# A change to a kernel

A Trainium2 kernel in raw Bass. Each change is traced through the code before it is run; then its result is given, and at the end why.

## The inputs

From the reference program:

~~~python
D_MODEL = 2048
BATCH = 1
SEQ = 256
DEPTH = 2
GRID_W = 64
CTX_LEN = 256
HEAD_DIM = 128
AXIS_DIM = HEAD_DIM // 2
N_Q_HEADS = 8
N_KV_HEADS = 2
ATTN_W = N_Q_HEADS * HEAD_DIM
KV_W = N_KV_HEADS * HEAD_DIM
CONV_W = D_MODEL - ATTN_W
SHORT_K = 3
KV_LO = ATTN_W
KV_HI = ATTN_W + 2 * KV_W
EVEN_IN_W = KV_HI + 3 * CONV_W
HYENA_W = D_MODEL
FILTER_BANDS = 16
FILTER_EMB = 1 + 2 * FILTER_BANDS
FILTER_HIDDEN = 64
FILTER_MOD_SHIFT = 0.05
D_FF = 4 * D_MODEL
ROPE_THETA = 10000.0
Q_BLOCK = 128
EPS = 1e-6
N_EVEN = (DEPTH + 1) // 2
N_ODD = DEPTH // 2
LAST_CTX_READ = ((DEPTH - 1) // 2) * 2
kernel_name = 'hybrid_gqa_shortconv_hyena_dit'
~~~

The reference program's inputs, by name, type and shape:

~~~text
x: float32 [1, 256, 2048]
c: float32 [1, 2048]
ctx: float32 [1, 256, 2048]
c_ctx: float32 [2048]
mod_w: float32 [2, 2048, 12288]
mod_b: float32 [2, 12288]
norm_mix_g: float32 [2, 2048]
norm_ffn_g: float32 [2, 2048]
ffn_w1: float32 [2, 2048, 8192]
ffn_w2: float32 [2, 8192, 2048]
ev_w_in: float32 [1, 2048, 4608]
ev_q_norm: float32 [1, 128]
ev_k_norm: float32 [1, 128]
ev_conv_w: float32 [1, 3, 1024]
ev_w_out: float32 [1, 2048, 2048]
od_w_in: float32 [1, 2048, 6144]
od_conv_w: float32 [1, 3, 6144]
od_conv_b: float32 [1, 6144]
od_f_w1: float32 [1, 33, 64]
od_f_b1: float32 [1, 64]
od_f_freq: float32 [1, 64]
od_f_w2: float32 [1, 64, 64]
od_f_b2: float32 [1, 64]
od_f_w3: float32 [1, 64, 4096]
od_f_decay: float32 [1, 4096]
od_skip: float32 [1, 2048]
od_w_out: float32 [1, 2048, 2048]
final_g: float32 [2048]
~~~

## The kernel

This version passes the check below. Parts that the changes do not touch are left out, as marked.

~~~python
import math
from contextlib import ExitStack
import concourse.bass as bass
import numpy as np
from concourse import mybir
ALU = mybir.AluOpType
ACT = mybir.ActivationFunctionType
AX = mybir.AxisListType
F32 = mybir.dt.float32
F32R = mybir.dt.float32r
ds = bass.ds
P = 128
D_MODEL = 2048
T = 256
NCH = D_MODEL // P
HEAD_DIM = 128
N_Q = 8
N_KV = 2
ATTN_W = N_Q * HEAD_DIM
KV_W = N_KV * HEAD_DIM
CONV_W = D_MODEL - ATTN_W
KV_HI = ATTN_W + 2 * KV_W
# ... lines 23 to 27 left out
EPS = 1e-6
SCALE = HEAD_DIM ** -0.5
NF = 2 * T
TWO_PI = 2 * math.pi
U_KV = 0
U_Q = 1
U_CONV = 3
# ... lines 35 to 41 left out
START_COLS = (4, 0, 5, 1, 6, 2, 7, 3)
MU_ATTN = 3
# ... lines 44 to 49 stand in the diff
def share(n, units, mods):
    return [(c // 8, c % 8) for c in range(n * mods * 8 // units, (n + 1) * mods * 8 // units)]
# ... lines 52 to 58 stand in the diff
TAB = {}
NTAB = 0
for _name, _n in (("ident", 128), ("ones", 128), ("pick", 2)):
    TAB[_name] = (NTAB, _n)
# ... lines 63 to 69 stand in the diff
class Steps:
    def __init__(self, eng, sem):
        self.eng, self.sem, self.base, self.n = eng, sem, 0, 0
    def done(self, ins):
        ins.then_inc(self.sem, 1)
        self.n += 1
        return self.base + self.n
    def wait(self, mark):
        self.eng.wait_ge(self.sem, mark)
    def last(self):
        return self.base + self.n
    def loop(self, count, per, start=0):
        return _StepsLoop(self, count, per, start)
class _StepsLoop:
    def __init__(self, steps, count, per, start):
        self.s, self.count, self.per, self.start = steps, count, per, start
# ... lines 86 to 90 left out
        s.base, s.n = (i - self.start) * self.per + self.base0 if self.start else i * self.per + self.base0, 0
# ... lines 92 to 97 left out
        s.base, s.n = self.base0 + self.count * self.per, 0
        return r
def kernel_body(nc, x_in, ctx_in, vec_in, tab_in, fwd_in, rope_in, inv_in, small_in, fw3_in, decay_in,
                    mod_first, mod_rest, ffn_w1, ffn_w2, ev_w_in, ev_w_out, od_w_in, od_w_out, out):
    stack = ExitStack()
    with stack:
        def sb(name, shape, dt=F32):
            return stack.enter_context(nc.sbuf_tensor(name, shape, dt))
        def sem(name):
            return stack.enter_context(nc.semaphore(name))
        with ExitStack() as early:
            early_a = early.enter_context(nc.sbuf_tensor("early_a", [P, NCH, 2 * T], F32))
            early_b = early.enter_context(nc.sbuf_tensor("early_b", [P, NCH, 2 * T], F32))
            decay = early.enter_context(nc.sbuf_tensor("decay", [P, 2, D_MODEL], F32))
            fw3 = early.enter_context(nc.sbuf_tensor("fw3", [P, 2, D_MODEL], F32))
        act_a = sb("act_a", [P, NCH, 2 * T], F32R)
        act_b = sb("act_b", [P, NCH, 2 * T], F32R)
        w_hi = sb("w_hi", [P, 2, 4 * 512], F32R)
        w_lo = sb("w_lo", [P, 2, 4 * 512], F32R)
# ... lines 117 to 123 left out
        late = sb("late", [P, 1024])
# ... lines 125 to 130 left out
        worked = sb("worked", [P, 4, T])
        sq_sum = sb("sq_sum", [P, T])
        rstd = sb("rstd", [P, T])
        scr = sb("scr", [P, SCR])
        acc4 = stack.enter_context(nc.psum_tensor("acc", [P, 4, 512], F32))
        aux4 = stack.enter_context(nc.psum_tensor("aux", [P, 4, 512], F32))
        acc, aux = ([four[:, i, :] for i in range(4)] for four in (acc4, aux4))
        BANKS = (acc4, aux4)
        NORM_BANKS = {2: acc, 3: acc, 4: acc, 5: acc}
        k_dram = nc.dram_tensor("k_freq", [4, P, 4, 512], F32, kind="Internal").ap()
        def v_(name, a=0, n=None):
            o, m = VEC[name]
            return vec[:, o + a:o + a + (m if n is None else n)]
        ident = tab[:, 0:128]
        ones = tab[:, 128:256]
        pick = tab[:, 256:258]
        fwd_first = early_b[:, 12:14, :]
# ... lines 148 to 154 stand in the diff
        ctx_raw = scr[:, 0:4096].rearrange("p (k t) -> p k t", k=NCH)
        f_sum = scr[:, 4096:5120].rearrange("p (t c) -> p t c", t=2)
        f_dif = scr[:, 5120:6144].rearrange("p (t c) -> p t c", t=2)
# ... lines 158 to 163 left out
        qT = scr[:, 0:2048].rearrange("p (h t) -> p h t", h=N_Q)
        kT = scr[:, 2048:3072].rearrange("p (g s) -> p g s", g=N_KV)
# ... lines 166 to 174 stand in the diff
            spare = (4096, 6144) if early else (2048, 3072)
# ... lines 176 to 183 stand in the diff
        yf = scr[:, 4096:6144].rearrange("p (r c) -> p r c", r=4)
        kf = scr[:, 6144:7168].rearrange("p (i c) -> p i c", i=2)
        stat = sb("stat", [P, 6, 24])
        hstat = sb("hstat", [P, 8])
# ... lines 188 to 204 left out
        rope_landed = sem("rope_landed")
# ... lines 206 to 208 left out
        hi_done = sem("hi_done")
        lo_done = sem("lo_done")
        hi_used = sem("hi_used")
        ws_free = sem("ws_free")
        psum_full = sem("psum_full")
# ... lines 214 to 221 stand in the diff
        m_pair = sem("m_pair")
        silu_full = sem("silu_full")
# ... lines 224 to 235 left out
        ms_full = sem("ms_full")
        var_ready = sem("var_ready")
        root_ready = sem("root_ready")
# ... lines 239 to 243 left out
        normed = sem("normed")
# ... lines 245 to 252 left out
        filt_made = sem("filt_made")
        kf_full = sem("kf_full")
# ... lines 255 to 270 stand in the diff
        p_ready = sem("p_ready")
        pt_full = sem("pt_full")
# ... lines 273 to 284 left out
        block = stack.enter_context(nc.Block())
        @block.sync
        def _(sp):
# ... lines 288 to 295 left out
            def mod_tiles(tiles, slots):
                for mu, i in tiles:
                    if isinstance(mu, int) and mu == 0 and i < 4:
                        if i == 0:
                            sp.wait_ge(filt_made, 8)
                        elif i == 1:
                            for stored in k_stored[0:2]:
                                sp.wait_ge(stored, 64)
                        elif i == 2:
                            sp.wait_ge(kf_full, 16)
                        else:
                            sp.wait_ge(row_turned, START)
                    elif isinstance(mu, int) and mu == MU_F1 and i < 4:
                        sp.wait_ge(m_steps, MU_F1 * 8)
                    elif slots is NARROW:
                        sp.wait_ge(m_steps, mu * 8 + (i - 1))
                    else:
# ... lines 313 to 319 stand in the diff
                    else:
                        sp.wait_ge(lo_done, (u - 1) * 4 + (kg + 1))
                    sp.dma_start(w_raw[:, kg, :].rearrange("p (c n) -> p c n", c=4),
# ... lines 323 to 329 stand in the diff
                return [(mu + m, i) for m, i in tiles]
            def mod_block(u, first=False):
# ... lines 332 to 342 left out
            mod_block(1)
            sp.dma_start(ctx_raw, ctx_in).then_inc(ctx_landed, 16)
# ... lines 345 to 352 stand in the diff
                sp.wait_ge(lo_done, (U_CONV - 1) * 4 + (kg + 1))
# ... lines 354 to 361 stand in the diff
            mod_tiles(mix_mods(0)[0:4], WIDE)
            for n in range(1, 10):
                if n < 6:
                    w, col = ev_w_in, n // 3 * 512 + (KV_HI + (2 * CONV_W, 0, CONV_W)[n % 3])
                else:
                    w, col = ev_w_out, n * 512 - 3072
                unit(U_CONV + n, w, 0, col, mix_mods(n), mix_mods(n - 1))
            def mlp_mods(q, u, w_row, w2_row, mu, count, before):
                for n in range(8):
                    w, row, col = (ffn_w1, w_row, q * 2048) if n < 4 else (ffn_w2, q * 2048 + w2_row, 0)
# ... lines 372 to 395 left out
            for n in range(4):
                sp.wait_ge(out_ready, 4 * n + 4)
                sp.dma_start(out[:, 4 * n:4 * n + 4, :], scr[:, 1024 * n:1024 * n + 1024]
                             .rearrange("p (k t) -> p k t", k=4)).then_inc(out_stored, 16)
# ... lines 400 to 414 stand in the diff
                        pe.wait_ge(psum_free, u * 4 + (ft - 3))
                for kg in range(4):
                    pe.wait_ge(hi_done, u * 4 + (kg + 1))
                    if ready is not None and not opening:
                        s, base, per = ready
                        pe.wait_ge(s, base + per * 4 * (kg + 1))
# ... lines 421 to 460 left out
            def gemm_wide(u, rhs, ready, banks, opening=False):
# ... lines 462 to 466 left out
                for kg in range(4):
# ... lines 468 to 475 left out
                    else:
                        if ready is not None:
                            pe.wait_ge(s, base + per * 4 * (kg + 1))
                        for ft in range(4):
                            if kg == 0:
                                pe.wait_ge(psum_free, u * 4 + (ft - 7))
                            for kc in range(4):
                                mm = high(kg, ft, kc)
                    mm.then_inc(hi_used, 1)
                    pe.wait_ge(lo_done, u * 4 + (kg + 1))
                    for ft in range(4):
# ... lines 487 to 490 left out
                        if kg == 3:
# ... lines 492 to 497 stand in the diff
                    mm = pe.matmul(bank[:, a + tt:a + tt + 1], sq_sum[:, tt * P:tt * P + P], ones[:, 0:1],
                                   start=True, stop=True)
                mm.then_inc(ms_full, 1)
            def norm_spread(n, out_):
                pe.wait_ge(diag_ready, n + 1)
                pe.matmul(out_, ones, sq_sum[:, :], start=True, stop=True).then_inc(bc_full, 1)
# ... lines 504 to 560 left out
            for u in range(1, START):
# ... lines 562 to 589 left out
                if u == 2:
                    pe.wait_ge(mc_ready, 2)
# ... lines 592 to 631 stand in the diff
                    pe.wait_ge(exp_done, i - 1)
                pe.matmul(aux[i % 2][:, :], qT[:, h, qt * P:qt * P + P], kT[:, h // 4, :],
# ... lines 634 to 641 left out
            def mix(h):
# ... lines 643 to 645 left out
                for kc in range(4):
# ... lines 647 to 660 stand in the diff
            mix(N_Q - 1)
# ... lines 662 to 666 left out
            pe.wait_ge(psum_free, 4 * (U_EVOUT + 2))
            gemm(U_EVOUT + 3, act_b, first=True, closing=True, banks=aux)
            norm(2)
            def mlp(q, u, n_in, v, opening=False, closing=False):
                for n in range(7 if closing else 8):
                    gemm_wide(u + n, *((act_a, (normed, n_in, 1)) if n < 4 else (act_b, (b_made, v, 1))),
                              banks=BANKS[n % 2], opening=opening and n == 0)
# ... lines 674 to 722 left out
        def _(dve):
            own = Steps(dve, dve_s)
            TT, TS, STT = dve.tensor_tensor, dve.tensor_scalar, dve.scalar_tensor_tensor
            def lo(u, kg, first=False):
                dve.wait_ge(hi_done, u * 4 + (kg + 1))
                if not first:
                    if kg == 1:
                        dve.wait_ge(psum_full, u * 4)
                    else:
                        dve.wait_ge(ws_free, u * 3 + (0, 0, 1, 2)[kg])
                TT(w_lo[:, kg % 2, :], w_raw[:, kg, :], w_hi[:, kg % 2, :].bitcast(F32), ALU.subtract)\
                    .then_inc(lo_done, 1)
            def mod_tiles(tiles, slots):
                for mu, i in tiles:
                    dve.wait_ge(m_landed[i % 4], mu * 32 + 16 * (i // 4 + 1))
                    raw = slots[i % 4]
                    STT(out=raw, in0=raw, scalar=1.0, in1=wide[:, i % 2 * 1024:i % 2 * 1024 + 1024], op0=ALU.mult,
                        op1=ALU.mult, accum_out=m_part[:, i:i + 1]).then_inc(m_steps, 1)
                    if i == 7:
                        dve.wait_ge(m_steps, mu * 8 + 8)
                        TT(m_part[:, 8:12], m_part[:, 0:8:2], m_part[:, 1:8:2], ALU.add).then_inc(m_pair, 1)
                        dve.wait_ge(m_pair, mu + 1)
                        TT(mv[:, ds(mu * 4 + 32, 4)], m_part[:, 8:12],
                           vec[:, ds(mu * 4 + (VEC["mod_b"][0] + 32), 4)], ALU.add).then_inc(mv_ready, 1)
            def body(u, fetched, post=None, mod=None, tiles=EIGHT, mid=None, last=False, slots=WIDE, closing=False):
                tiles = [] if mod is None else [(mod + m, i) for m, i in tiles]
                part = [tiles[len(tiles) * i // 4:len(tiles) * (i + 1) // 4] for i in range(4)]
                mod_tiles(part[0], slots)
                lo(u, 2)
                if mid:
                    mid()
                mod_tiles(part[1], slots)
                lo(u, 3)
                mod_tiles(part[2], slots)
                if not last:
                    lo(u + 1, 0)
                mod_tiles(part[3], slots)
                fetched()
                if not last and not closing:
                    lo(u + 1, 1)
                if post:
                    post()
            def fetch(u, ft, dst):
                dve.wait_ge(psum_full, u * 4 + (ft + 1))
                dve.tensor_copy(dst, acc[ft][:, 0:T]).then_inc(psum_free, 1)
# ... lines 768 to 817 left out
            def closing_residual(u, m, gate, xu, step, banks=acc):
                def add(i):
                    dve.wait_ge(sq_act, xu * 4 + (33 + i))
                    dve.wait_ge(sq_steps, step + i)
                    TT(sq_sum[:, :], sq_sum[:, :], worked[:, i, :], ALU.add).then_inc(sq_steps, 1)
                for ft in range(4):
                    dve.wait_ge(psum_full, u * 4 + (ft + 1))
                    xc = x[:, m * 4 + ft, :]
                    STT(out=xc, in0=banks[ft][:, 0:T], scalar=mv[:, m * 4 + gate + ft:m * 4 + gate + ft + 1], in1=xc,
                        op0=ALU.mult, op1=ALU.add).then_inc(psum_free, 1)
# ... lines 828 to 845 stand in the diff
            def modulate(base, items, n_rstd, between=None):
                dve.wait_ge(rstd_ready, n_rstd)
                for i in range(len(items) + 2):
                    if i < len(items):
                        src, r, g, _, dst, k = items[i]
                        if i >= 4:
                            dve.wait_ge(normed, base + i - 3)
                        STT(out=center(i % 4), in0=src[:, k, :], scalar=g[:, k:k + 1], in1=r[:, :],
                            op0=ALU.mult, op1=ALU.mult).then_inc(xn_ready, 1)
                    if i >= 2:
                        _, _, _, shift, dst, k = items[i - 2]
                        dve.wait_ge(nrm_hi, base + i - 1)
# ... lines 858 to 933 left out
            lo(0, 1, True)
# ... lines 935 to 987 stand in the diff
                own.wait(own.done(dve.reciprocal(hstat[:, 6 + p:7 + p], hstat[:, 4 + p:5 + p])))
                TS(prob[:, p, :], prob[:, p, :], hstat[:, 6 + p:7 + p], None, ALU.mult).then_inc(p_ready, 1)
# ... lines 990 to 993 left out
            for i in range(2 * N_Q):
# ... lines 995 to 1002 stand in the diff
            head_low(N_Q - 2)
# ... lines 1004 to 1152 left out
            for n in range(4):
                dve.wait_ge(scaled_ready, 4 * n + 4)
                four = scr[:, 1024 * n:1024 * n + 1024].rearrange("p (k t) -> p k t", k=4)
                TT(four, four, rstd[:, :].unsqueeze(1).to_broadcast([P, 4, T]), ALU.mult).then_inc(out_ready, 4)
        @block.scalar
        def _(act):
            own = Steps(act, act_s)
            def f(out_, in_, func, **kw):
                return act.activation(out_, in_, func, **kw)
            def hi(u, kg, first=False):
                act.wait_ge(landed[kg], u * 16 + (16 * START + 16))
                if not first:
                    act.wait_ge(hi_used, u * 4 + (kg - 1))
                    act.wait_ge(lo_done, u * 4 + (kg - 1))
                f(w_hi[:, kg % 2, :], w_raw[:, kg, :], ACT.Copy).then_inc(hi_done, 1)
# ... lines 1168 to 1174 stand in the diff
                hi(u, 3)
                if late_mid:
                    late_mid()
                if not last:
# ... lines 1179 to 1184 stand in the diff
                    evac()
                if closing and not last:
                    hi(u + 1, 1)
            def high(dst, val):
                for ft in range(4):
                    act.wait_ge(b_val, val + (ft + 1))
                    f(act_b[:, dst(ft), 0:T], worked[:, ft, :], ACT.Copy).then_inc(b_hi, 1)
            def squares(u, m):
                for ft in range(4):
                    act.wait_ge(psum_free, u * 4 + (ft + 1))
# ... lines 1195 to 1286 left out
            row_copy(7)
            spectrum_out(3, (2, 3))
# ... lines 1289 to 1314 stand in the diff
                act.wait_ge(pt_full, i + 1)
                if h >= 2:
# ... lines 1317 to 1319 left out
            def head_high(h):
                act.wait_ge(o_full, h + 1)
# ... lines 1322 to 1327 stand in the diff
                    head_high((i - 5) // 2)
            copy_turned(2 * N_Q - 2)
# ... lines 1330 to 1332 left out
            act.dma_start(late[:, :], inv_in).then_inc(inv_landed, 16)
            act.dma_start(scr[:, 1024:2048], fwd_in).then_inc(inv_landed, 16)
# ... lines 1335 to 1358 left out
            def turned(j):
                for tt in range(2):
                    act.wait_ge(ut_full, j * 2 + (tt + 1))
                    f(uT[:, tt, :], aux[tt][:, :], ACT.Copy).then_inc(ut_ready, 1)
            def hyena(j, first=False):
                for n in range(3):
                    body(j * 3 + (U_D + n), mid=None if n or first else (lambda: y_high(j - 1)),
                         late_mid=(lambda: turned(j)) if n == 2 else None)
# ... lines 1367 to 1381 left out
                mlp(q, q * 8 + U_F1, 88, q * 16 + 80)
            mlp(3, 24 + U_F1, 88, 128, closing=True, last=True)
# ... lines 1384 to 1389 stand in the diff
    t_norm = (t / f4(T - 1)).astype(f4)
    bands = np.arange(1, BANDS + 1, dtype=f4)
# ... lines 1392 to 1400 left out
    axis = HEAD_DIM // 2
    freq = (1.0 / (f4(10000.0) ** (np.arange(0, axis, 2, dtype=f4) / f4(axis)))).astype(f4)
    n = np.arange(T)
# ... lines 1404 to 1410 stand in the diff
        for half in range(2):
# ... lines 1412 to 1423 stand in the diff
    g = {k: np.asarray(v) for k, v in inputs.items()}
    feats_t, minus_t, minus_back, tab, fwd, inv, rope = constants()
    def chunked(a):
        return np.ascontiguousarray(a.reshape(T, NCH, P).transpose(2, 1, 0))
    def columns(a):
        return a.reshape(-1, P).T
    vec = np.zeros((P, NVEC), np.float32)
# ... lines 1431 to 1437 stand in the diff
        vec[:, VEC[name][0]:VEC[name][0] + VEC[name][1]] = a
    for name in ("f_b1", "f_freq", "f_b2"):
        vec[0:FHID, VEC[name][0]] = g["od_" + name].reshape(-1)
    for tt in range(2):
        vec[:, VEC["minus_t"][0] + 2 * tt] = minus_t[tt * P:tt * P + P]
        vec[:, VEC["minus_t"][0] + 2 * tt + 1] = minus_back[tt * P:tt * P + P]
    small = np.zeros((FHID, 4 * T), np.float32)
# ... lines 1445 to 1450 stand in the diff
        "fw3_in": g["od_f_w3"][0].reshape(FHID, 2, D_MODEL),
        "decay_in": np.broadcast_to(g["od_f_decay"].reshape(1, 2, D_MODEL), (P, 2, D_MODEL)),
# ... lines 1453 to 1467 left out
~~~

## The check

Each version is built for the chip and then run in the instruction-level simulator with its race detector on. The run must end, and the outputs must be finite and agree with the reference within bounds. A version can fail by a data race, a semaphore race, a deadlock, NaN or inf, wrong values, a read of memory that it has not written, or a refusal by the build. The simulator fills memory that was never written with NaN and refuses most reads of bytes that still belong to an earlier tile.

## Change 1, to the kernel above

~~~diff
--- before.py
+++ after.py
@@ -44,6 +44,7 @@
 MU_MIX = 4
 MU_F0 = 12
 LOW_F0 = 36
+ATTN_TILES = (3, 5, 7, 8, 9, 11, 13, 15)
 MU_D = 32
 MU_F1 = 36
 EIGHT = [(0, i) for i in range(8)]
@@ -52,7 +53,7 @@
 VEC = {}
 NVEC = 0
 for _name, _n in (("c", 16), ("c_ctx", 16), ("mod_b", 192), ("mix_g", 32), ("ffn_g", 32), ("final_g", 16),
-                  ("q_norm", 1), ("k_norm", 1), ("ev_conv", 24), ("od_conv", 144), ("od_conv_b", 48),
+                  ("ev_conv", 24), ("od_conv", 144), ("od_conv_b", 48),
                   ("skip", 16), ("f_b1", 1), ("f_freq", 1), ("f_b2", 1), ("minus_t", 4)):
     VEC[_name] = (NVEC, _n)
     NVEC += _n
@@ -63,7 +64,6 @@
     NTAB += _n
 SCR = 7168
 NORM_STEPS = (17, 34, 51, 119, 136, 204)
-ROT_INDEX = {0: 0, 2: 1, 3: 2, 4: 3, 5: 4}
 TWO_PI_PARTS = (6.28125, 0.0019350051879882812, 3.0199159795074593e-07)
 ROUND = 1.5 * 2.0 ** 23
 PI_IN = 3.1415925
@@ -148,7 +148,6 @@
         sq_early = early_b[:, 14:16, :].rearrange("p k (h t) -> p (k h) t", h=2)
         fwd = scr[:, 1024:2048].rearrange("p (t f) -> p t f", t=2)
         inv = late[:, :].rearrange("p (r t) -> p r t", r=4)
-        rope = late
         fh = late[0:FHID, 0:2 * T].rearrange("p (i t) -> p i t", i=2)
         feats = late[0:FEMB, 2 * T:3 * T + FHID]
         fw2 = late[0:FHID, 3 * T + FHID:3 * T + 2 * FHID]
@@ -166,9 +165,14 @@
         vtok = scr[:, 3072:4096].rearrange("p (g k d) -> p g k d", g=N_KV, k=4)
         prob = scr[:, 4096:5120].rearrange("p (i s) -> p i s", i=2)
         probT = scr[:, 5120:7168].rearrange("p (i k t) -> p i k t", i=2, k=4)
-        vT = scr[:, 5120:6144].rearrange("p (g s) -> p g s", g=N_KV)
-        hsq = scr[:, 4096:5120].rearrange("p (i s) -> p i s", i=2)
-        diag = scr[:, 6144:7168].rearrange("p (i s) -> p i s", i=2)
+        cos_q, sin_q, g_q, g_k = late[:, 0:2 * P], late[:, 2 * P:4 * P], late[:, 4 * P:6 * P], late[:, 6 * P:8 * P]
+        cos_k, sin_k = scr[:, 5120:5120 + 2 * P], scr[:, 5120 + 2 * P:5120 + 4 * P]
+        upper = early_b[:, 8:16, :].rearrange("p k t -> p (k t)")
+        k_tok = upper[:, 0:1024].rearrange("p (b n) -> p b n", b=4)
+        k_tmp = upper[:, 1024:1536].rearrange("p (b n) -> p b n", b=2)
+        sq_dump = upper[:, 1536:2560].rearrange("p (i d) -> p i d", i=8)
+        q_tok = upper[:, 2560:3584].rearrange("p (b n) -> p b n", b=2)
+        q_tmp = upper[:, 3584:4096]
         c_blk = scr[:, 4096:5120].rearrange("p (f t) -> p f t", f=4)
         y_blk = scr[:, 5120:6144].rearrange("p (f t) -> p f t", f=4)
         def m_slots(early):
@@ -176,8 +180,6 @@
             return [m_raw[:, 0, :], m_raw[:, 1, :]] + [scr[:, a:a + 1024] for a in spare]
         EARLY, WIDE = m_slots(True), m_slots(False)
         NARROW = [m_raw[:, i % 2, :] for i in range(4)]
-        def pair(n):
-            return kT[:, :, n * T:n * T + T] if n < 2 else qT[:, 2 * n - 4:2 * n - 2, :]
         u_blk = scr[:, 0:1024].rearrange("p (f t) -> p f t", f=4)
         x0_blk = scr[:, 2048:3072].rearrange("p (f t) -> p f t", f=4)
         uT = scr[:, 3072:4096].rearrange("p (t c) -> p t c", t=2)
@@ -214,8 +216,6 @@
         psum_free = sem("psum_free")
         low_copied = sem("low_copied")
         x_done = sem("x_done")
-        ctx_full = sem("ctx_full")
-        ctx_free = sem("ctx_free")
         dve_s = sem("dve_s")
         act_s = sem("act_s")
         m_steps = sem("m_steps")
@@ -255,16 +255,14 @@
         kout_ready = sem("kout_ready")
         k_stored = [sem(f"k_stored{i}") for i in range(4)]
         hsq_ready = sem("hsq_ready")
-        hsum_full = sem("hsum_full")
         hvar_ready = sem("hvar_ready")
         hroot_ready = sem("hroot_ready")
-        hdiag_ready = sem("hdiag_ready")
-        hbc_full = sem("hbc_full")
-        hn_ready = sem("hn_ready")
-        rot_full = sem("rot_full")
-        head_ready = sem("head_ready")
-        vt_full = sem("vt_full")
-        vt_ready = sem("vt_ready")
+        k_ready = sem("k_ready")
+        kt_full = sem("kt_full")
+        kt_copied = sem("kt_copied")
+        q_ready = sem("q_ready")
+        qt_full = sem("qt_full")
+        qt_copied = sem("qt_copied")
         s_full = sem("s_full")
         negmax_ready = sem("negmax_ready")
         exp_done = sem("exp_done")
@@ -313,7 +311,7 @@
                         sp.wait_ge(m_steps, mu * 8 + (i - 3))
                     sp.dma_start(slots[i % 4], mod_rest[ds(mu * 512 + i // 2 * P, P), i % 2 * 1024:i % 2 * 1024 + 1024])\
                         .then_inc(m_landed[i % 4], 16)
-            def unit(u, w, row, col, own=(), before=(), first=False, slots=WIDE, old=None):
+            def unit(u, w, row, col, own=(), before=(), first=False, slots=WIDE, old=None, rest=2):
                 for kg in range(4):
                     if first:
                         raw_free(START, kg)
@@ -323,7 +321,7 @@
                                  w[ds(row + kg * 512, 512), ds(col, 512)].rearrange("(c p) n -> p c n", p=P))\
                         .then_inc(landed[kg], 16)
                     if kg < 2:
-                        mod_tiles(before[2 * kg + 4:2 * kg + 6], old or slots)
+                        mod_tiles(before[rest * kg + 4:rest * kg + rest + 4], old or slots)
                     else:
                         mod_tiles(own[2 * kg - 4:2 * kg - 2], slots)
             def mods(mu, tiles=EIGHT):
@@ -345,8 +343,8 @@
             for i in range(2, START):
                 mod_block(i)
             unit(U_KV, ev_w_in, 0, ATTN_W, mods(0), first=True, slots=EARLY)
-            unit(U_Q, ev_w_in, 0, 0, mods(1), mods(0), slots=EARLY)
-            unit(U_Q + 1, ev_w_in, 0, 512, mods(2), mods(1), slots=EARLY)
+            unit(U_Q, ev_w_in, 0, 0, mods(2)[0:4], mods(0) + mods(1), slots=EARLY, rest=6)
+            unit(U_Q + 1, ev_w_in, 0, 512, mods(2)[4:8], slots=EARLY)
             def mix_mods(n):
                 return mods(MU_MIX, share(n, 10, 8)) if n >= 0 else ()
             for kg in range(4):
@@ -354,8 +352,6 @@
                 sp.dma_start(w_raw[:, kg, :].rearrange("p (c n) -> p c n", c=4),
                              ev_w_in[kg * 512:kg * 512 + 512, KV_HI + 2 * CONV_W:KV_HI + 2 * CONV_W + 512]
                              .rearrange("(c p) n -> p c n", p=P)).then_inc(landed[kg], 16)
-                if kg < 2:
-                    mod_tiles(mods(2)[2 * kg + 4:2 * kg + 6], EARLY)
             mod_tiles(mods(MU_ATTN), NARROW)
             sp.wait_ge(o_full, N_Q)
             sp.wait_ge(m_steps, MU_MIX * 8)
@@ -400,15 +396,11 @@
             sp.wait_ge(out_stored, 64)
         @block.tensor
         def _(pe):
-            def gemm(u, rhs, ready=None, with_ctx=False, mid=None, first=False, opening=False, closing=False, banks=acc):
+            def gemm(u, rhs, ready=None, mid=None, first=False, opening=False, closing=False, banks=acc):
                 def product(part, kg, ft, kc, a):
                     k = 4 * kg + kc
                     w = (w_hi if part == "hi" else w_lo)[:, kg % 2, kc * 512 + ft * P:kc * 512 + ft * P + P]
                     start, stop = k == 0 and part == "hi" and a == 0, k == 15 and part == "lo"
-                    if with_ctx:
-                        mm = pe.matmul(aux[ft][:, 0:T], w, act_b[:, k, a:a + T], start=start, stop=stop)
-                        if stop:
-                            mm.then_inc(ctx_full, 1)
                     return pe.matmul(banks[ft][:, 0:T], w, rhs[:, k, a:a + T], start=start, stop=stop)
                 def bank(ft):
                     if not first:
@@ -492,6 +484,31 @@
                             mm.then_inc(psum_full, 1)
                     if kg < 3:
                         mm.then_inc(ws_free, 1)
+            def gemm_tokens(u, tiles, ready=None, late_mid=None):
+                for kg in range(4):
+                    pe.wait_ge(hi_done, u * 4 + (kg + 1))
+                    if ready is not None:
+                        s, base, per = ready
+                        pe.wait_ge(s, base + per * 4 * (kg + 1))
+                    for bank, src, t in tiles:
+                        for kc in range(4):
+                            k = 4 * kg + kc
+                            for a in (0, T):
+                                mm = pe.matmul(bank, src[:, k, a + t:a + t + P], w_hi[:, kg % 2, kc * 512:kc * 512 + 512],
+                                               start=(k == 0 and a == 0), stop=False)
+                    mm.then_inc(hi_used, 1)
+                    pe.wait_ge(lo_done, u * 4 + (kg + 1))
+                    for bank, src, t in tiles:
+                        for kc in range(4):
+                            k = 4 * kg + kc
+                            mm = pe.matmul(bank, src[:, k, t:t + P], w_lo[:, kg % 2, kc * 512:kc * 512 + 512],
+                                           start=False, stop=(k == 15))
+                        if kg == 3:
+                            mm.then_inc(psum_full, 4 // len(tiles))
+                    if kg < 3:
+                        mm.then_inc(ws_free, 1)
+                    if kg == 2 and late_mid:
+                        late_mid()
             def norm_sums(n, bank, a):
                 pe.wait_ge(sq_steps, NORM_STEPS[n])
                 for tt in range(2):
@@ -592,40 +609,25 @@
                     norm_sums(1, acc[3], 16)
             pe.wait_ge(mc_ready, START)
             pe.wait_ge(kout_ready, 16)
-            gemm(U_KV, act_a, (normed, 0, 2), with_ctx=True, first=True)
-            with pe.Fori(0, 2) as m:
-                gemm(m + U_Q, act_a)
-            pe.wait_ge(psum_free, 4 * U_CONV)
-            pe.wait_ge(ctx_free, 4)
-            for g in range(N_KV):
-                for kc in range(4):
-                    mm = pe.transpose(acc[g][:, kc * P:kc * P + P], vT[:, g, kc * P:kc * P + P], ident)
-                mm.then_inc(vt_full, 1)
-            for n in range(6):
-                pe.wait_ge(hsq_ready, n + 1)
-                for i in range(4):
-                    mm = pe.matmul(aux[0][:, 4 * n + i:4 * n + i + 1], hsq[:, n % 2, i * P:i * P + P], ones[:, 0:1],
-                                   start=True, stop=True)
-                mm.then_inc(hsum_full, 1)
-            def partners(n):
-                if n == 1:
-                    return
-                pe.wait_ge(hn_ready, n + 1)
-                if ROT_INDEX[n] >= 2:
-                    pe.wait_ge(head_ready, ROT_INDEX[n] - 1)
-                for i in range(2):
-                    mm = pe.matmul(acc[2 + ROT_INDEX[n] % 2][:, i * T:i * T + T], rope[:, 2 * T:2 * T + P],
-                                   pair(n)[:, i, :], start=True, stop=True)
-                mm.then_inc(rot_full, 1)
-            pe.wait_ge(rope_landed, 16)
-            for n in range(6):
-                pe.wait_ge(hdiag_ready, n + 1)
-                if n >= 2:
-                    pe.wait_ge(hn_ready, n - 1)
-                pe.matmul(aux[1 + n % 2][:, :], ones, diag[:, n % 2, :], start=True, stop=True).then_inc(hbc_full, 1)
-                if n >= 1:
-                    partners(n - 1)
-            partners(5)
+            def turn_keys():
+                pe.wait_ge(k_ready, 1)
+                pe.wait_ge(psum_free, 4 * U_KV + 4)
+                for g in range(N_KV):
+                    for b in range(4):
+                        mm = pe.transpose(acc[g][:, b * P:b * P + P], k_tok[:, b, g * P:g * P + P], ident)
+                    mm.then_inc(kt_full, 1)
+            def turn_queries(m, banks):
+                pe.wait_ge(q_ready, 2 * m + 2)
+                pe.wait_ge(hsq_ready, 8 * m + 16)
+                for h in range(4):
+                    for tt in range(2):
+                        mm = pe.transpose(banks[h // 2][:, h % 2 * T + tt * P:h % 2 * T + tt * P + P],
+                                          q_tok[:, tt, h * P:h * P + P], ident)
+                    if h % 2:
+                        mm.then_inc(qt_full, 1)
+            gemm_tokens(U_KV, [(acc[0], act_a, 0), (acc[1], act_a, P), (acc[2], act_b, 0), (acc[3], act_b, P)], (normed, 0, 2))
+            gemm_tokens(U_Q, [(aux[0], act_a, 0), (aux[1], act_a, P)], late_mid=turn_keys)
+            gemm_tokens(U_Q + 1, [(aux[2], act_a, 0), (aux[3], act_a, P)], late_mid=lambda: turn_queries(0, acc[2:4]))
             def scores(i):
                 h, qt = divmod(i, 2)
                 if i >= 2:
@@ -647,14 +649,17 @@
                     mm = pe.matmul(acc[2 + h % 2][:, 0:T], vtok[:, h // 4, kc, :], probT[:, h % 2, kc, :],
                                    start=(kc == 0), stop=(kc == 3))
                 mm.then_inc(o_full, 1)
-            pe.wait_ge(vt_ready, 2)
-            pe.wait_ge(hn_ready, 6)
-            pe.wait_ge(head_ready, 5)
+            pe.wait_ge(kt_copied, 2)
+            pe.wait_ge(qt_copied, 2)
             scores(0)
             scores(1)
             for i in range(2 * N_Q):
+                if i == 6:
+                    pe.wait_ge(qt_copied, 4)
                 if i + 2 < 2 * N_Q:
                     scores(i + 2)
+                if i == 4:
+                    turn_queries(1, aux[2:4])
                 turn(i)
                 if i % 2 and i >= 3:
                     mix((i - 3) // 2)
@@ -828,18 +833,18 @@
                     if ft:
                         add(ft - 1)
                 add(3)
-            def root(width, src, n, full, var, rootr, div):
-                dve.wait_ge(full, n)
-                s = [stat[:, i, 0:width] for i in range(6)]
-                TS(s[0], src, 1.0 / div, EPS, ALU.mult, ALU.add).then_inc(var, 1)
-                dve.wait_ge(rootr, n if var is var_ready else 1)
+            def root(src, n):
+                dve.wait_ge(ms_full, n)
+                s = [stat[:, i, 0:2] for i in range(6)]
+                TS(s[0], src, 1.0 / D_MODEL, EPS, ALU.mult, ALU.add).then_inc(var_ready, 1)
+                dve.wait_ge(root_ready, n)
                 own.wait(own.done(dve.reciprocal(s[2], s[1])))
                 own.wait(own.done(TT(s[3], s[2], s[2], ALU.mult)))
                 own.wait(own.done(TT(s[4], s[3], s[0], ALU.mult)))
                 own.wait(own.done(TS(s[5], s[4], -0.5, 1.5, ALU.mult, ALU.add)))
                 own.wait(own.done(TT(s[3], s[2], s[5], ALU.mult)))
             def norm(n, sums=None):
-                root(2, NORM_BANKS[n][0][:, 0:2] if sums is None else sums, n + 1, ms_full, var_ready, root_ready, D_MODEL)
+                root(NORM_BANKS[n][0][:, 0:2] if sums is None else sums, n + 1)
                 for tt in range(2):
                     ins = TS(sq_sum[:, tt * P:tt * P + P], ident, stat[:, 3, tt:tt + 1], None, ALU.mult)
                 ins.then_inc(diag_ready, 1)
@@ -935,53 +940,76 @@
             dve.wait_ge(normed, 32)
             for stored in k_stored:
                 dve.wait_ge(stored, 64)
-            def keys_values():
-                for ft in range(4):
-                    fetch(U_KV, ft, (kT if ft < 2 else vT)[:, ft % 2, 0:T])
-                for ft in range(4):
-                    dve.wait_ge(ctx_full, ft + 1)
-                    dve.tensor_copy((kT if ft < 2 else vT)[:, ft % 2, T:2 * T], aux[ft][:, 0:T])\
-                        .then_inc(ctx_free, 1)
+            def head_tables():
+                own.wait(own.done(dve.memset(stat[:, 5, 8:16], -0.5)))
+                dve.wait_ge(rope_landed, 16)
+                by_tile = lambda ap: ap.rearrange("p (t d) -> p t d", t=2)
+                for i, (k_table, q_table) in enumerate(((cos_k, cos_q), (sin_k, sin_q))):
+                    gk, gq = (g[:, i * P:i * P + P].unsqueeze(1).to_broadcast([P, 2, P]) for g in (g_k, g_q))
+                    own.wait(own.done(TT(by_tile(k_table), by_tile(q_table), gk, ALU.mult)))
+                    own.wait(own.done(TT(by_tile(q_table), by_tile(q_table), gq, ALU.mult)))
+            def rotated(dst, tmp, src, cos, sin, heads):
+                own.done(TT(dst.rearrange("p (h d) -> p h d", h=heads), src.rearrange("p (h d) -> p h d", h=heads),
+                            cos.unsqueeze(1).to_broadcast([P, heads, P]), ALU.mult))
+                for half in range(2):
+                    o = tmp.rearrange("p (h a f j) -> p h a f j", h=heads, a=2, f=2)[:, :, :, half, :]
+                    i = src.rearrange("p (h a f j) -> p h a f j", h=heads, a=2, f=2)[:, :, :, 1 - half, :]
+                    t = sin.rearrange("p (a f j) -> p a f j", a=2, f=2)[:, :, half, :].unsqueeze(1)
+                    mark = own.done(TT(o, i, t.to_broadcast([P, heads, 2, 32]), ALU.mult))
+                own.wait(mark)
+                return TT(dst, dst, tmp, ALU.add)
+            def head_var(n):
+                dve.wait_ge(hsq_ready, 8 * n + 8)
+                c = slice(8 * n, 8 * n + 8)
+                TS(stat[:, 1, c], stat[:, 0, c], 1.0 / HEAD_DIM, EPS, ALU.mult, ALU.add).then_inc(hvar_ready, 1)
+            def keys():
+                dve.wait_ge(psum_full, 4 * U_KV + 4)
+                for tt in range(2):
+                    own.done(rotated(k_tok[:, tt, :], k_tmp[:, tt, :], acc[tt][:, 0:KV_W], cos_k[:, tt * P:tt * P + P],
+                                     sin_k[:, tt * P:tt * P + P], N_KV))
+                head_var(0)
+            def keys_scaled():
+                own.wait(own.last())
+                dve.wait_ge(hroot_ready, 1)
+                for b in range(4):
+                    for g in range(N_KV):
+                        c = slice(g * P, g * P + P)
+                        r = stat[:, 2, 2 * b + g:2 * b + g + 1]
+                        if b < 2:
+                            ins = TS(k_tok[:, b, c], k_tok[:, b, c], r, None, ALU.mult)
+                        else:
+                            ins = STT(out=k_tok[:, b, c], in0=acc[b][:, c], scalar=r, in1=g_k[:, 0:P], op0=ALU.mult, op1=ALU.mult)
+                ins.then_inc(k_ready, 1)
+            def queries(m, tt):
+                dve.wait_ge(psum_full, 4 * (U_Q + m) + 2 * tt + 2)
+                if m:
+                    dve.wait_ge(qt_full, 2)
+                if tt:
+                    dve.wait_ge(q_ready, 2 * m + 1)
+                rotated(q_tok[:, tt, :], q_tmp, aux[2 * m + tt][:, :], cos_q[:, tt * P:tt * P + P],
+                        sin_q[:, tt * P:tt * P + P], 4).then_inc(q_ready, 1)
+            def query_scales(m):
+                dve.wait_ge(hroot_ready, m + 2)
+                c = slice(8 * m + 8, 8 * m + 16)
+                own.done(TS(stat[:, 3, c], stat[:, 2, c], SCALE, None, ALU.mult))
+                TS(stat[:, 4, c], stat[:, 2, c], -SCALE, None, ALU.mult).then_inc(psum_free, 4)
+                dve.wait_ge(psum_free, 4 * (U_Q + m) + 4)
+            def first_queries():
+                queries(0, 0)
+                queries(0, 1)
+                head_var(1)
             dve.wait_ge(silu_wide, 4)
-            body(U_KV, keys_values, mod=0, slots=EARLY)
-            def queries(m):
-                for ft in range(4):
-                    fetch(m + U_Q, ft, qT[:, ds(m * 4 + ft, 1), :].rearrange("p o t -> p (o t)"))
-            with own.loop(2, 0) as m:
-                body(m + U_Q, lambda: queries(m), mod=m + 1, slots=EARLY)
-            root(24, aux[0][:, 0:24], 6, hsum_full, hvar_ready, hroot_ready, HEAD_DIM)
-            cos2 = rope[:, 0:T].unsqueeze(1).to_broadcast([P, 2, T])
-            sin2 = rope[:, T:2 * T].unsqueeze(1).to_broadcast([P, 2, T])
-            def diagonals(n):
-                if n >= 2:
-                    dve.wait_ge(hbc_full, n - 1)
-                for i in range(4):
-                    ins = TS(diag[:, n % 2, i * P:i * P + P], ident, stat[:, 3, 4 * n + i:4 * n + i + 1], None, ALU.mult)
-                ins.then_inc(hdiag_ready, 1)
-            def two(ap):
-                return ap.rearrange("p (i t) -> p i t", i=2)
-            def rotate(n):
-                m = ROT_INDEX[n]
-                dve.wait_ge(rot_full, m + 1)
-                tmp = two(worked[:, :, :].rearrange("p f t -> p (f t)")[:, m % 2 * 512:m % 2 * 512 + 512])
-                own.done(TT(tmp, two(acc[2 + m % 2][:, :]), sin2, ALU.mult))
-                own.wait(own.done(TT(pair(n), pair(n), cos2, ALU.mult)))
-                TT(pair(n), pair(n), tmp, ALU.add).then_inc(head_ready, 1)
-            diagonals(0)
-            for n in range(6):
-                if n + 1 < 6:
-                    diagonals(n + 1)
-                dve.wait_ge(hbc_full, n + 1)
-                STT(out=pair(n), in0=pair(n), scalar=v_("k_norm" if n < 2 else "q_norm"), in1=two(aux[1 + n % 2][:, :]),
-                    op0=ALU.mult, op1=ALU.mult).then_inc(hn_ready, 1)
-                if n >= 1 and n - 1 != 1:
-                    rotate(n - 1)
-            rotate(5)
+            body(U_KV, lambda: None, keys, mod=0, tiles=EIGHT + [(1, i) for i in range(8)], mid=head_tables, slots=EARLY)
+            body(U_Q, lambda: None, first_queries, mod=2, tiles=EIGHT[0:4], mid=keys_scaled, slots=EARLY)
+            body(U_Q + 1, lambda: None, None, mod=2, tiles=EIGHT[4:8], mid=lambda: query_scales(0), slots=EARLY, closing=True)
+            def stat_of(i, row):
+                c = 8 + i // 8 * 8 + i % 2 * 4 + i // 2 % 4
+                return stat[:, row, c:c + 1]
             def largest(i):
                 p = i % 2
                 dve.wait_ge(s_full, i + 1)
                 own.wait(own.done(dve.tensor_reduce(hstat[:, p:p + 1], aux[p][:, :], AX.X, ALU.max)))
-                TS(hstat[:, 2 + p:3 + p], hstat[:, p:p + 1], -SCALE, None, ALU.mult).then_inc(negmax_ready, 1)
+                TS(hstat[:, 2 + p:3 + p], hstat[:, p:p + 1], stat_of(i, 4), None, ALU.mult).then_inc(negmax_ready, 1)
             def normalize(i):
                 p = i % 2
                 dve.wait_ge(exp_done, i + 1)
@@ -995,8 +1023,16 @@
                 largest(i)
                 if i:
                     normalize(i - 1)
-                if i % 2:
-                    mod_tiles([(MU_ATTN, i // 2)], NARROW)
+                if i in (1, 2):
+                    queries(1, i - 1)
+                if i == 3:
+                    head_var(2)
+                if i == 4:
+                    lo(U_CONV, 1)
+                if i == 6:
+                    query_scales(1)
+                if i in ATTN_TILES:
+                    mod_tiles([(MU_ATTN, ATTN_TILES.index(i))], NARROW)
                 if i % 2 and i >= 5:
                     head_low((i - 5) // 2)
             normalize(2 * N_Q - 1)
@@ -1168,7 +1204,7 @@
             def low_halves(u, banks):
                 act.wait_ge(psum_full, u * 4 + 4)
                 f(summed[:, :, 1:T + 1], banks[:, :, T:2 * T], ACT.Copy).then_inc(low_copied, 4)
-            def body(u, evac=None, mid=None, late_mid=None, last=False, closing=False, banks=None):
+            def body(u, evac=None, mid=None, late_mid=None, last=False, closing=False, banks=None, turned=None):
                 hi(u, 2)
                 if mid:
                     mid()
@@ -1179,6 +1215,8 @@
                     hi(u + 1, 0)
                     if banks is not None:
                         low_halves(u, banks)
+                    if turned:
+                        turned()
                     if not closing:
                         hi(u + 1, 1)
                 if evac:
@@ -1289,26 +1327,42 @@
             hi(0, 0, True)
             hi(0, 1, True)
             modulate(24, ctx_items(3))
-            act.dma_start(rope[:, 0:2 * T + P], rope_in).then_inc(rope_landed, 16)
-            body(U_KV)
-            with act.Fori(0, 2) as m:
-                body(m + U_Q)
-            act.wait_ge(psum_free, 4 * U_CONV)
-            for g in range(N_KV):
-                act.wait_ge(vt_full, g + 1)
-                f(vtok[:, g, :, :].rearrange("p k d -> p (k d)"), acc[g][:, :], ACT.Copy).then_inc(vt_ready, 1)
-            for n in range(6):
-                if n >= 2:
-                    act.wait_ge(hsum_full, n - 1)
-                f(hsq[:, n % 2, :].rearrange("p (i t) -> p i t", i=2), pair(n), ACT.Square).then_inc(hsq_ready, 1)
-            act.wait_ge(hvar_ready, 1)
-            f(stat[:, 1, :], stat[:, 0, :], ACT.Sqrt).then_inc(hroot_ready, 1)
+            act.dma_start(late[:, :], rope_in).then_inc(rope_landed, 16)
+            def head_squares(n, i, src):
+                f(sq_dump[:, i, :], src, ACT.Square, accum_out=stat[:, 0, 8 * n + i:8 * n + i + 1]).then_inc(hsq_ready, 1)
+            def key_squares():
+                act.wait_ge(psum_full, 4 * U_KV + 4)
+                for b in range(4):
+                    for g in range(N_KV):
+                        head_squares(0, 2 * b + g, acc[b][:, g * P:g * P + P])
+                for b in range(4):
+                    f(vtok[:, :, b, :], acc[b][:, KV_W:2 * KV_W].rearrange("p (g d) -> p g d", g=N_KV), ACT.Copy)\
+                        .then_inc(psum_free, 1)
+            def query_squares(m, tt):
+                act.wait_ge(psum_full, 4 * (U_Q + m) + 2 * tt + 2)
+                for h in range(4):
+                    head_squares(m + 1, 4 * tt + h, aux[2 * m + tt][:, h * P:h * P + P])
+            def keys_turned():
+                for g in range(N_KV):
+                    act.wait_ge(kt_full, g + 1)
+                    f(kT[:, g, :], acc[g][:, :], ACT.Copy).then_inc(kt_copied, 1)
+            def queries_turned(m, banks):
+                for i in range(2):
+                    act.wait_ge(qt_full, 2 * m + i + 1)
+                    f(qT[:, 4 * m + 2 * i:4 * m + 2 * i + 2, :].rearrange("p h t -> p (h t)"), banks[i][:, :], ACT.Copy)\
+                        .then_inc(qt_copied, 1)
+            body(U_KV, key_squares)
+            body(U_Q, lambda: (query_squares(0, 0), query_squares(0, 1)), turned=keys_turned)
+            body(U_Q + 1, turned=lambda: queries_turned(0, acc[2:4]))
+            def scale_of(i):
+                c = 8 + i // 8 * 8 + i % 2 * 4 + i // 2 % 4
+                return stat[:, 3, c:c + 1]
             def exponent(i):
                 p = i % 2
                 act.wait_ge(negmax_ready, i + 1)
                 if i >= 2:
                     act.wait_ge(pt_full, i - 1)
-                f(prob[:, p, :], aux[p][:, :], ACT.Exp, bias=hstat[:, 2 + p:3 + p], scale=SCALE,
+                f(prob[:, p, :], aux[p][:, :], ACT.Exp, bias=hstat[:, 2 + p:3 + p], scale=scale_of(i),
                   accum_out=hstat[:, 4 + p:5 + p]).then_inc(exp_done, 1)
             def copy_turned(i):
                 h, qt = divmod(i, 2)
@@ -1322,6 +1376,10 @@
                 f(act_b[:, h, 0:T], acc[2 + h % 2][:, 0:T], ACT.Copy).then_inc(b_hi, 1)
             for i in range(2 * N_Q):
                 exponent(i)
+                if i < 2:
+                    query_squares(1, i)
+                if i == 5:
+                    queries_turned(1, aux[2:4])
                 if i >= 2:
                     copy_turned(i - 2)
                 if i % 2 and i >= 5:
@@ -1384,6 +1442,12 @@
             norm_root(5)
             scaled(3)
             norm_spread(5, rstd, NORM_BANKS[5][1][:, 0:T])
+        @block.gpsimd
+        def _(pool):
+            for n in range(3):
+                pool.wait_ge(hvar_ready, n + 1)
+                c = slice(8 * n, 8 * n + 8)
+                pool.tensor_tensor(stat[:, 2, c], stat[:, 1, c], stat[:, 5, 8:16], ALU.pow).then_inc(hroot_ready, 1)
 def constants():
     f4 = np.float32
     t = np.arange(T, dtype=f4)
@@ -1404,7 +1468,6 @@
     row, col = (n // GRID_W).astype(f4), (n % GRID_W).astype(f4)
     cos = np.zeros((P, T), f4)
     sin = np.zeros((P, T), f4)
-    perm = np.zeros((P, P), f4)
     q = HEAD_DIM // 4
     for a, pos in enumerate((row, col)):
         an = (pos[None, :] * freq[:, None]).astype(f4)
@@ -1412,12 +1475,10 @@
             lo = a * axis + half * q
             cos[lo:lo + q] = np.cos(an)
             sin[lo:lo + q] = np.sin(an) * (1 if half else -1)
-            other = a * axis + (1 - half) * q
-            perm[other + np.arange(q), lo + np.arange(q)] = 1
     back = np.zeros(T, f4)
     back[1:] = -t_norm[:-1]
     return feats.T.copy(), -t_norm, back, tab, fwd.reshape(P, -1).astype(f4), inv.reshape(P, 4 * T).astype(f4), \
-        np.concatenate([cos, sin, perm], axis=1).astype(f4)
+        np.concatenate([a.T.reshape(2, P, P).transpose(1, 0, 2).reshape(P, T) for a in (cos, sin)], axis=1).astype(f4)
 def kernel(**inputs):
     import concourse.bacc as bacc
     from concourse.bass_utils import run_bass_kernel_spmd
@@ -1431,7 +1492,7 @@
     put = {
         "c": columns(g["c"]), "c_ctx": columns(g["c_ctx"]), "mod_b": columns(g["mod_b"]),
         "mix_g": columns(g["norm_mix_g"]), "ffn_g": columns(g["norm_ffn_g"]), "final_g": columns(g["final_g"]),
-        "q_norm": columns(g["ev_q_norm"]), "k_norm": columns(g["ev_k_norm"]), "ev_conv": columns(g["ev_conv_w"]),
+        "ev_conv": columns(g["ev_conv_w"]),
         "od_conv": columns(g["od_conv_w"]), "od_conv_b": columns(g["od_conv_b"]), "skip": columns(g["od_skip"]),
     }
     for name, a in put.items():
@@ -1445,6 +1506,9 @@
     small[0:FEMB, 2 * T:3 * T] = feats_t
     small[0:FEMB, 3 * T:3 * T + FHID] = g["od_f_w1"][0]
     small[0:FHID, 3 * T + FHID:3 * T + 2 * FHID] = g["od_f_w2"][0]
+    gains = [b for a in (g["ev_q_norm"].reshape(P), g["ev_k_norm"].reshape(P))
+             for b in (a, a.reshape(2, 2, P // 4)[:, ::-1, :].reshape(P))]
+    rope = np.concatenate([rope, np.broadcast_to(np.concatenate(gains).reshape(1, 4 * P), (P, 4 * P))], axis=1)
     arrays = {
         "x_in": chunked(g["x"][0]), "ctx_in": chunked(g["ctx"][0]), "vec_in": vec, "tab_in": tab, "fwd_in": fwd,
         "rope_in": rope, "inv_in": inv, "small_in": small,
~~~

### Trace

1. Hunks in order.
   - Constants: `ATTN_TILES` added; `q_norm`/`k_norm` leave `VEC`; `ROT_INDEX` goes.
   - Views: `cos_q, sin_q, g_q, g_k` in `late`; `cos_k, sin_k` in scr 5120:5632; `k_tok, k_tmp, sq_dump, q_tok, q_tmp` in `early_b` chunks 8 to 15.
   - Semaphores: the `ctx_*`, `hbc`, `rot`, `vt` family replaced by `k_ready, kt_full, kt_copied, q_ready, qt_full, qt_copied`.
   - SP: `unit` gains `rest`; tiles of mu 0, 1, 2 regrouped.
   - PE: `gemm_tokens`, `turn_keys`, `turn_queries`.
   - DVE: `root` narrowed, `head_tables`, `rotated`, `keys`, `queries`, `query_scales`.
   - ACT: squares with accumulator, V copies, turned copies. Pool: a `pow`. Host: rope layout and gains.

2. Do SP and DVE still agree on modulation tiles? `before` is 16 long for U_Q: kg0 gives `before[4:10]`, kg1 `before[10:16]`; the first four come from U_KV's own list. DVE's U_KV parts are 4 each. Tile (1,1) waits m_steps 6, reached within DVE part 1. Tile (1,7) waits 12, reached after part 2, which needs only `lo(0,3)`. Part 3 waits on (1,4) to (1,7), whose DMAs wait 9 to 12. Then (2,0) waits 13 and (2,3) waits 16, all from part 3. Tile (2,4) waits 17, the first tile of body(U_Q). MU_ATTN's (3,0) waits 23, past m_raw[0]'s last user (2,4), step 21. The orders match.

3. Does the PE/ACT/DVE chain hang at `turn_keys`? PE calls it after kg 2 of U_Q, needing k_ready 1 and psum_free 4. DVE's `keys_scaled` follows `lo(1,2)`, which needs hi_done 7 and ws_free 4, both from kg 0 and 1 traffic. It also needs hroot 1, from hvar 1, from hsq 8, from ACT's `key_squares`, issued before `hi(1,2)`. ACT's `keys_turned` follows `hi(2,0)`, which needs hi_used 7; that increment precedes `late_mid`. `hi(2,1)` comes after, and DVE reaches `lo(2,1)` only then. No cycle. For `turn_queries(0)`: q_ready 2 and hsq 16 come from the ends of body(U_Q), which need psum_full 6 and 8, given at U_Q kg 3 (4 // 2 each). Closed.

4. Do psum_free counts mix? ACT adds 4 after V copies, DVE adds 4 in `query_scales(0)`, 4 in `query_scales(1)`. Can DVE's 4 satisfy PE's wait for 4 early? They follow hroot 2, thus hsq 16, whose ACT squares are issued after the V copies; the Trainium skill's PSUM page calls the ScalarE queue strict FIFO. Totals are 4, 8, 12, which match `4 * (U_Q + m) + 4` and the second convolution gemm's 9 to 12.

5. Who owns the `early_b` chunks? `act_b` lies over them. ACT writes `sq_dump` and DVE writes `k_tok` only after psum_full 4, the last `act_b` matmul of U_KV. Attention writes `act_b[:, h, ...]` with h up to 7, below chunk 8. Offsets run 0, 1024, 1536, 2560, 3584 to 4096, with no overlap. `q_tmp` reuse: tt=1 waits q_ready 1; m=1 waits qt_full 2, itself behind q_ready 2. `k_tmp` has two halves.

6. scr and late. EARLY slots are 4096:5120 and 6144:7168, so `cos_k, sin_k` at 5120:5632 miss them. The former `f_dif` there is finished once `k_stored` is waited. `probT` overwrites it after the keys are rotated. `late` is filled with 512 + 512 columns, and DVE waits `rope_landed` 16. The late inverse DMA is issued by ACT after its `qt_full` waits, which sit behind every table read.

7. Arithmetic. `gemm_tokens` has tokens stationary and 512 weight columns moving: one bank each, `start` only at k=0, a=0 per bank. Each bank has its own group, so no has_written clearing crosses groups. K is columns 0:256, V 256:512. `rotated` computes x·g·cos plus partner·g(partner)·sin; the host's second gain copy swaps halves of 32, and sin is negative for half 0, matching the removed permutation. The q factor enters by `scale_of` and by the negated maximum times -SCALE·r; r is positive, so the maximum stays the maximum. Column: i=9 gives 8+8+4+0=20; writer m=1, tt=1, h=0 gives 16+4=20. i=15 gives 8+8+4+3=23.

8. `stat` hazards. Row 5 columns 8:16 are -0.5 by a waited memset before hvar 1; `root` touches only columns 0:2. Row 0 is written by ACT before hsq is counted. Row 2 is written by Pool and waited by hroot. Rows 3 and 4 are followed by DVE's psum_free wait before `negmax_ready` releases ACT. Pool touches only SBUF, so no PSUM rule is met. Whether its `pow` is accepted the Trainium skill does not say. V and vector operands: each STT or TT has at most one PSUM input. The sin operand has three free dims (heads, 2, 32), within the 3-D patterns.

9. Attention. scores(0) overwrites aux[0] after qt_copied 2, behind q_ready 2 and hsq 16. mix(0) uses acc[2] after qt_copied 2; acc[0:2] are free by kt_copied 2. At PE i=4, scores(6) needs exp_done 5; `turn_queries(1)` then needs q_ready 4 (DVE i=2) and hsq 24 (ACT i=1). ACT i=5 copies; PE i=6 waits qt_copied 4 just before scores(8). DVE i=4 `lo(U_CONV,1)` needs hi_done 14, done by ACT before attention, and psum_full 12. No hang through i=15.

10. Same-bank reads. ACT's squares and DVE's `keys` both read acc[0] after psum_full 4; likewise aux[0] to aux[3] for queries. Does anything order them? No. The skill's PSUM page says read against read on one bank and quadrant also collides on silicon. Both accesses are reads, so no value depends on their order, and every write to those banks waits for both. A memory race detector would need a write; whether this one also models bank collisions of reads is not shown.

11. Weighing: waits, counts, layouts and aliasing all close. The riskiest new accesses are the ACT/DVE shared-bank reads and Pool's `pow`; later overwrites of the query banks are closed by `pe.wait_ge(hsq_ready, 8 * m + 16)` with q_ready. The forecast is a pass, with a bank conflict as the main alternative.

Verdict before the run: it passes the check (chance of passing: 75 in 100).

### Result

The version failed with a data race.

~~~text
PsumBankConflict: PSUM bank conflict (core 0): Activation READ(acc) and the earlier DVE READ(acc) both use PSUM bank 0, partitions 0-31, and nothing orders them: the earlier instruction is DVE instruction #217 and engine Activation is only synchronized with DVE instructions through #202.
Prior Instruction I-16141 : DVE TensorTensor out=[dt.float32@early_b_set+5152:[[8192, 128], [64, 4], [1, 32]]] in=[dt.float32@acc_set:[[2048, 128], [64, 4], [1, 32]], dt.float32@scr_set+5408:[[7168, 128], [0, 2], [64, 2], [1, 32]]] op=AluOpType.mult  update:S[dve_s]++1
Current Instruction I-20612 : ACT Activation wait:S[psum_full]>=4 out=[dt.float32@early_b_set+5632:[[8192, 128], [1, 128]], dt.float32@stat_set:[[144, 128], [1, 1]]] in=[dt.float32@acc_set:[[2048, 128], [1, 128]], 0, 1, 0] func=ActivationFunctionType.Square  update:S[hsq_ready]++1
~~~

## Trying a fix

Step 10 found this: the Square of `key_squares`, waiting `psum_full` 4, and DVE #217, the sine product in `keys`, both read `acc` bank 0; Activation knows DVE only through #202. The query reads need ordering too, as do the V copies against `keys_scaled` on `acc[2]` and `acc[3]`.

~~~diff
--- before.py
+++ after.py
@@ -964,5 +964,5 @@
                 TS(stat[:, 1, c], stat[:, 0, c], 1.0 / HEAD_DIM, EPS, ALU.mult, ALU.add).then_inc(hvar_ready, 1)
             def keys():
-                dve.wait_ge(psum_full, 4 * U_KV + 4)
+                dve.wait_ge(psum_free, 4 * U_KV + 4)
                 for tt in range(2):
                     own.done(rotated(k_tok[:, tt, :], k_tmp[:, tt, :], acc[tt][:, 0:KV_W], cos_k[:, tt * P:tt * P + P],
@@ -983,4 +983,5 @@
             def queries(m, tt):
                 dve.wait_ge(psum_full, 4 * (U_Q + m) + 2 * tt + 2)
+                dve.wait_ge(hsq_ready, 8 * m + 4 * tt + 12)
                 if m:
                     dve.wait_ge(qt_full, 2)
~~~

`psum_free` 4 puts every DVE read of the four `acc` banks behind ACT's squares and V copies. `hsq_ready` 12, 16, 20 and 24 do the same for `aux[0]` to `aux[3]`. ACT issues those reads after `hi(1, 1)`, `hi(2, 1)`, `exponent(0)` and `exponent(1)`, none needing the held DVE work, so no cycle appears. Pool's `pow` and the later attention hand-overs remain unproven, which keeps the chance moderate. Chance of passing: 73 in 100.

The patched version passed the check.

The run confirms that these waits satisfy the check; the version was not run on a chip. The patch cures the fault. It gives up the overlap of `keys` and each query rotation with ACT's reads; for the keys it also waits for the V copies of `acc[2]` and `acc[3]`, more than banks 0 and 1 need. One claim is false: "as do the V copies against `keys_scaled`". `lo(U_Q, 2)` already ordered those. Pool's `pow` now passes too.

## Why change 1 failed

Before the change DVE alone fetched the key, value and query products from PSUM, and ACT's next reads of `acc` stood behind `act.wait_ge(psum_free, 4 * U_CONV)`. The result shows the rule that the check applies: two engines using one bank and partition group with nothing ordering them is a conflict, even when both only read.

A chip would be harmed if the reads overlap: the Trainium skill's PSUM page reports that ScalarE-read with VectorE-read on one bank and quadrant raises `PSUM_COLLISION` and mostly returns wrong data. The run shows only that nothing orders the reads here, not that they overlap in time.

The trace in hindsight. Step 10 found the exact pair and dismissed it: "Both accesses are reads, so no value depends on their order". That contradicts the PSUM page it had just cited, where colliding readers mostly get wrong data. It then supposed that "A memory race detector would need a write", although the result reports exactly such a pair of reads as a data race. Having answered "No" to whether anything orders them, the step already held the failure. Step 11's claim that the waits "all close" is therefore false.

A related place is not a second fault. `keys_scaled` reads `acc[b]` for b of 2 and 3, and `hroot_ready` 1 alone would not put it after ACT's V copies from those banks. It runs after `lo(U_Q, 2)`, though, which waits for `hi_done` 7, and ACT issues that `hi(1, 2)` after the V copies in its in-order queue. The query pairs on `aux`, which step 10 did name, had no such order; the patched version gives them one through `hsq_ready`. The wait counts recomputed in steps 2, 3 and 9 hold.

To carry over. When a change makes ScalarE and VectorE both consume the same matmul output, check for an order between them per PSUM bank and quadrant, even if both only read. Two waits on the same `psum_full` count release both engines and order neither.
